# A change to a kernel

A Trainium2 kernel in Tile. Each change is traced through the code before it is run; then its result is given, and at the end why.

## The inputs

From the reference program:

~~~python
D_MODEL = 1024
BATCH = 1
SEQ = 512
DEPTH = 2
GRID_W = 64
CTX_LEN = 256
N_MIXERS = 2
N_HEADS = 8
KV_HEADS = 2
GROUP = N_HEADS // KV_HEADS
HEAD_DIM = D_MODEL // N_HEADS
Q_DIM = N_HEADS * HEAD_DIM
KV_DIM = KV_HEADS * HEAD_DIM
AXIS_DIM = HEAD_DIM // 2
AXIS_PAIRS = AXIS_DIM // 2
ROPE_THETA = 10000.0
Q_BLOCK = 128
ATTN_SCALE = 1.0 / math.sqrt(HEAD_DIM)
POOL_WINDOWS = (2, 4, 8, 16)
POOL_GROUPS = len(POOL_WINDOWS)
POOL_CH = D_MODEL // POOL_GROUPS
D_FF = 2816
CONV_W = 3
N_MOD = 6
EPS = 1e-6
kernel_name = "hybrid_attn_pool_convffn_diffusion_trunk"
_drawn_inputs = setup_inputs
def setup_inputs(seed: int = 0) -> dict:
    key = jax.random.key(seed)
    ks = jax.random.split(key, 32)
    f32 = jnp.float32
    n_attn = (DEPTH + N_MIXERS - 1) // N_MIXERS
    n_pool = DEPTH // N_MIXERS
    nrm = lambda k, shape, s: jax.random.normal(k, shape, f32) * s
    gain = lambda k, shape: 1.0 + 0.05 * jax.random.normal(k, shape, f32)
    return {
        "x": nrm(ks[0], (BATCH, SEQ, D_MODEL), 1.0),
        "c": nrm(ks[1], (BATCH, D_MODEL), 1.0),
        "ctx": nrm(ks[2], (BATCH, CTX_LEN, D_MODEL), 1.0),
        "c_ctx": nrm(ks[3], (D_MODEL,), 1.0),
        "w_mod": nrm(ks[4], (DEPTH, D_MODEL, N_MOD * D_MODEL), 0.5 * D_MODEL ** -0.5),
        "b_mod": nrm(ks[5], (DEPTH, N_MOD * D_MODEL), 0.02),
        "g_pre_mix": gain(ks[6], (DEPTH, D_MODEL)),
        "g_post_mix": gain(ks[7], (DEPTH, D_MODEL)),
        "g_pre_ffn": gain(ks[8], (DEPTH, D_MODEL)),
        "g_post_ffn": gain(ks[9], (DEPTH, D_MODEL)),
        "w_qkv": nrm(ks[10], (n_attn, D_MODEL, Q_DIM + 2 * KV_DIM), D_MODEL ** -0.5),
        "g_q": gain(ks[11], (n_attn, HEAD_DIM)),
        "g_k": gain(ks[12], (n_attn, HEAD_DIM)),
        "w_o": nrm(ks[13], (n_attn, Q_DIM, D_MODEL), Q_DIM ** -0.5),
        "w_pool": nrm(ks[14], (n_pool, POOL_GROUPS, POOL_CH, POOL_CH), POOL_CH ** -0.5),
        "b_pool": nrm(ks[15], (n_pool, POOL_GROUPS, POOL_CH), 0.02),
        "pool_scale": gain(ks[16], (n_pool, D_MODEL)),
        "w_up": nrm(ks[17], (DEPTH, D_MODEL, 2 * D_FF), D_MODEL ** -0.5),
        "conv_w": nrm(ks[18], (DEPTH, CONV_W, D_FF), CONV_W ** -0.5),
        "conv_b": nrm(ks[19], (DEPTH, D_FF), 0.02),
        "w_down": nrm(ks[20], (DEPTH, D_FF, D_MODEL), D_FF ** -0.5),
    }
def setup_inputs(seed=0):
    import zlib
    import numpy as np
    out = dict(_drawn_inputs(seed))
    spreads = {}
    factors = {'g_pre_mix': 3.556,
     'g_post_mix': 2.795,
     'g_post_ffn': 2.804,
     'g_q': 8.0,
     'g_k': 8.0,
     'b_pool': 8.0,
     'pool_scale': 4.211,
     'conv_b': 8.0}
    for name, (base, spread) in spreads.items():
        noise = np.random.default_rng([zlib.crc32(name.encode()), seed]).standard_normal(out[name].shape)
        drawn = base * np.exp(spread * noise) if base else spread * noise
        out[name] = __import__('jax').numpy.asarray(drawn.astype(out[name].dtype))
    for name, factor in factors.items():
        out[name] = (out[name] * factor).astype(out[name].dtype)
    return out
~~~

## The kernel

This version passes the check below.

~~~python
import math
from contextlib import ExitStack
import numpy as np
import concourse.bass as bass
import concourse.tile as tile
from concourse import mybir
from concourse._compat import with_exitstack
from concourse.masks import make_identity
F32 = mybir.dt.float32
F32R = mybir.dt.float32r
AF = mybir.ActivationFunctionType
ALU = mybir.AluOpType
AX = mybir.AxisListType
P = 128
D = 1024
SEQ = 512
CTX = 256
KT = D // P
TT = SEQ // P
CT = CTX // P
H = 8
KV = 2
GRP = H // KV
HD = 128
NK = SEQ + CTX
NKT = NK // P
DFF = 2816
FT = DFF // P
GRID_W = 64
THETA = 10000.0
EPS = 1e-6
SCALE = 1.0 / math.sqrt(HD)
WINDOWS = (2, 4, 8, 16)
HALO = 8
BW = 3 * P + 2 * HALO
NSLOT = 64
@with_exitstack
def trunk(ctx: ExitStack, tc: tile.TileContext, a, out: bass.AP):
    nc = tc.nc
    V, S, G, T = nc.vector, nc.scalar, nc.gpsimd, nc.tensor
    const = ctx.enter_context(tc.tile_pool(name="const", bufs=1))
    wp = ctx.enter_context(tc.tile_pool(name="wp", bufs=5))
    work = ctx.enter_context(tc.tile_pool(name="work", bufs=4))
    small = ctx.enter_context(tc.tile_pool(name="small", bufs=4))
    dram = ctx.enter_context(tc.tile_pool(name="dram", bufs=2, space=bass.MemoryType.DRAM))
    def psum_pool(name):
        return tc.tile_pool(name=name, bufs=1, space=bass.MemoryType.PSUM, reuse_waits="tile")
    banks = ExitStack()
    psum = banks.enter_context(psum_pool("psum0"))
    bank_ = [psum.tile([P, 512], F32, name=f"b{i}") for i in range(8)]
    def bank(i):
        return bank_[i]
    base = nc.bump_sbuf(NSLOT * 2048)[0]
    def place(name, i, shape, dt=F32R):
        return nc.alloc_sbuf_tensor_at(name, [P, *shape], dt, offset=base + int(i * 2048)).ap()
    def slots(name, i, n, dt=F32R):
        return place(name, i, (n, 512), dt)
    def flat(z):
        return z.rearrange("p a b -> p (a b)")
    def rows(name, i, n=2, dt=F32):
        return flat(slots(name, i, n, dt))
    def F(z):
        return z.bitcast(F32)
    ident = const.tile([P, P], F32, name="ident")
    make_identity(nc, ident)
    mhalf = const.tile([P, 8], F32, name="mhalf")
    G.memset(mhalf, -0.5)
    ones = const.tile([33, P], F32R, name="ones")
    one32 = slots("one32", 16, 1, F32)[:33, 0, :P]
    V.memset(one32, 1.0)
    V.tensor_copy(ones, one32)
    gcols = const.tile([P, 4, 2, KT], F32, name="gcols")
    bmod = const.tile([P, 2, 6, KT], F32, name="bmod")
    convc = const.tile([P, 2, FT, 4], F32, name="convc")
    mods = const.tile([P, 2, 6, KT], F32, name="mods")
    cmods = const.tile([P, 2, KT], F32, name="cmods")
    Acol = const.tile([P, 2, 2, KT], F32, name="Acol")
    Acx = const.tile([P, KT], F32, name="Acx")
    Gcol = const.tile([P, 2, 2, KT], F32, name="Gcol")
    scrow = rows("scrow", 60)
    Grow = const.tile([P, D], F32, name="Grow")
    cvt = slots("cvt", 62, 2, F32)
    h32 = const.tile([P, KT, P], F32, name="h32")
    x = [const.tile([P, D], F32, name=f"x{t}") for t in range(TT)]
    def mm3(ps, lhs, rhs, first, last):
        (lh, ll), (rh, rl) = lhs, rhs
        T.matmul(ps, lh, rh, start=first, stop=False)
        T.matmul(ps, lh, rl, start=False, stop=False)
        T.matmul(ps, ll, rh, start=False, stop=last)
    def split(hi, lo, src):
        S.copy(hi, src)
        V.tensor_sub(lo, src, F(hi))
    def load_raw(src):
        raw = wp.tile([P, 1024], F32, tag="raw", name="raw", bufs=2)
        nc.sync.dma_start(out=raw, in_=src)
        return raw
    def load_w(src, n, dst=None):
        raw = load_raw(src)
        if dst is None:
            hi = wp.tile([P, 1024], F32R, tag="whi", name="whi")
            lo = wp.tile([P, 1024], F32R, tag="wlo", name="wlo")
        else:
            hi, lo = dst
        split(hi, lo, raw)
        return tuple(z.rearrange("p (a b) -> p a b", a=n) for z in (hi, lo))
    def row_tile(name):
        return work.tile([P, D], F32, tag="row", name=name)
    def power(v, n):
        r = small.tile([P, 4], F32, tag="rr", name="rr")
        G.tensor_tensor(r[:, :n], v, mhalf[:, :n], op=ALU.pow)
        return r[:, :n]
    def rstd(ss, n, dim):
        v = small.tile([P, 4], F32, tag="rv", name="rv")
        V.tensor_scalar(v[:, :n], ss, 1.0 / dim, EPS, op0=ALU.mult, op1=ALU.add)
        return power(v[:, :n], n)
    HALVES = (slice(0, 512), slice(512, D))
    def rstd_halves(halves, junk):
        ss = small.tile([P, 2], F32, tag="ss2", name="ss2")
        v = small.tile([P, 2], F32, tag="rv2", name="rv2")
        for c in range(2):
            S.activation(junk[:, HALVES[c]], halves[c], AF.Square, accum_out=ss[:, c:c + 1])
        V.tensor_scalar(v[:, 0:1], ss[:, 0:1], 1.0 / D, EPS, op0=ALU.mult, op1=ALU.add)
        V.tensor_scalar(v[:, 1:2], ss[:, 1:2], 1.0 / D, v[:, 0:1], op0=ALU.mult, op1=ALU.add)
        return power(v[:, 1:2], 1)
    def rstd_row(src, junk):
        ss = small.tile([P, 1], F32, tag="ss", name="ss")
        S.activation(junk, src, AF.Square, accum_out=ss)
        return rstd(ss, 1, D)
    mjunk = rows("mjunk", 50)
    mraw = [None]
    def mod_chunk(i, v, j):
        raw = row_tile("mraw") if mraw[0] is None else mraw[0]
        nc.sync.dma_start(out=raw, in_=a["w_mod"][i, v, j])
        bias = bmod[:, i, v, j:j + 1]
        V.tensor_tensor_reduce(raw, raw, scrow, 1.0, bias, ALU.mult, ALU.add, mods[:, i, v, j:j + 1])
    def mod_vector(i, v, then=None):
        def last():
            mod_chunk(i, v, KT - 1)
            if then is not None:
                then()
        return [lambda j=j: mod_chunk(i, v, j) for j in range(KT - 1)] + [last]
    def gain_col(i, n):
        V.scalar_tensor_tensor(Acol[:, i, n, :], mods[:, i, 3 * n + 1, :], 1.0, gcols[:, n, i, :],
                               op0=ALU.add, op1=ALU.mult)
    def gate_col(i, n):
        V.tensor_mul(Gcol[:, i, n, :], mods[:, i, 3 * n + 2, :], gcols[:, 2 + n, i, :])
    def to_row(dst, col):
        d = dram.tile([KT, P], F32, tag="bounce", name="bounce")
        nc.sync.dma_start(out=d.rearrange("j p -> p j"), in_=col)
        nc.sync.dma_start(out=dst, in_=d.rearrange("j p -> (j p)").unsqueeze(0).broadcast_to([P, D]))
    bg = []
    def background(n):
        for _ in range(min(n, len(bg))):
            bg.pop(0)()
    hT = slots("hT", 0, 2 * KT)
    def h_ops(sl):
        return [(hT[:, k, sl], hT[:, KT + k, sl]) for k in range(KT)]
    def halves(z):
        return [z[:, c] for c in HALVES]
    def pre_norm(t, pair, xn, A, Bc):
        r = rstd_halves(halves(x[t]), xn)
        ps = [z.rearrange("p (j s) -> p j s", s=P) for z in pair]
        sl = slice(t * P, (t + 1) * P)
        for c in range(2):
            V.tensor_scalar(xn[:, HALVES[c]], x[t][:, HALVES[c]], r, None, op0=ALU.mult)
            for j in range(4):
                f = 4 * c + j
                T.transpose(ps[c][:, j, :], xn[:, f * P:(f + 1) * P], ident)
        for c in range(2):
            for j in range(4):
                f = 4 * c + j
                if c == 0:
                    V.tensor_scalar(h32[:, f, :], ps[c][:, j, :], A[:, f:f + 1], Bc[:, f:f + 1],
                                    op0=ALU.mult, op1=ALU.add)
                else:
                    S.activation(h32[:, f, :], ps[c][:, j, :], AF.Identity, bias=Bc[:, f:f + 1], scale=A[:, f:f + 1])
        for c in range(2):
            k = slice(4 * c, 4 * c + 4)
            split(hT[:, k, sl], hT[:, KT + 4 * c:KT + 4 * c + 4, sl], h32[:, k, :])
    def post_norm(y, junk, Gt, t):
        r = rstd_halves(y, junk)
        for c in range(2):
            V.scalar_tensor_tensor(y[c], y[c], r, Gt[:, HALVES[c]], op0=ALU.mult, op1=ALU.mult)
            V.tensor_add(x[t][:, HALVES[c]], x[t][:, HALVES[c]], y[c])
    def out_proj(tiles, order, lhs, src, nk, done, each, last=4):
        nb = nk // 2
        def block(t, c, kk, w):
            for k2 in range(2):
                k = 2 * kk + k2
                mm3(B2[t][c], lhs(k, t), (w[0][:, k2, :], w[1][:, k2, :]), k == 0, k == nk - 1)
        tail = []
        for c in range(2):
            for kk in range(nb):
                w = load_w(src(c, kk), 2)
                if c == 1 and kk >= nb - last:
                    tail.append((kk, w))
                else:
                    for t in (order if c == 0 and kk == 0 else tiles):
                        block(t, c, kk, w)
                each(c, kk)
        for t in tiles:
            for kk, w in tail:
                block(t, 1, kk, w)
            done(t)
    crow = row_tile("crow")
    nc.sync.dma_start(out=crow, in_=a["c"][0].broadcast_to([P, D]))
    S.activation(scrow, crow, AF.Silu)
    nc.sync.dma_start(out=bmod, in_=a["b_mod"])
    nc.sync.dma_start(out=gcols, in_=a["gcols"])
    cscrow = rows("cscrow", 48)
    mraws = [rows(f"mraw{n}", 54 + 2 * n) for n in range(3)]
    first = [(v, j) for j in range(KT) for v in range(2)]
    def first_load():
        n = len(KT * [0]) * 2 - len(first)
        v, j = first.pop(0)
        raw = mraws[n % 3]
        nc.sync.dma_start(out=raw, in_=a["w_mod"][0, v, j])
        bias = bmod[:, 0, v, j:j + 1]
        V.tensor_tensor_reduce(mjunk, raw, cscrow, 1.0, bias, ALU.mult, ALU.add, cmods[:, v, j:j + 1])
        V.tensor_tensor_reduce(raw, raw, scrow, 1.0, bias, ALU.mult, ALU.add, mods[:, 0, v, j:j + 1])
    ccrow = row_tile("ccrow")
    nc.sync.dma_start(out=ccrow, in_=a["c"][1].broadcast_to([P, D]))
    S.activation(cscrow, ccrow, AF.Silu)
    first_load()
    xnT = []
    for n in range(CT + TT):
        xn = rows(f"xn{n}", 16 + 2 * n)
        if n < CT:
            src = row_tile("cx")
            nc.sync.dma_start(out=src, in_=a["ctx"][n * P:(n + 1) * P, :])
        else:
            src = x[n - CT]
            nc.sync.dma_start(out=src, in_=a["x"][(n - CT) * P:(n - CT + 1) * P, :])
        r = rstd_row(src, xn)
        S.activation(xn, src, AF.Copy, scale=r)
        xnT.append(xn)
        if n % 2 == 1:
            first_load()
    cTs = [(slots(f"cT{n}", 44 + 2 * n, 2), slots(f"c32{n}", 52 + n, 1, F32)[:, 0, :CTX]) for n in range(2)]
    hh32 = h32.rearrange("p (n a) b -> p n (a b)", n=2)
    wkv = []
    for j in range(KT):
        while first and first[0][1] <= j:
            first_load()
        js = slice(j, j + 1)
        V.scalar_tensor_tensor(Acol[:, 0, 0, js], mods[:, 0, 1, js], 1.0, gcols[:, 0, 0, js], op0=ALU.add, op1=ALU.mult)
        V.scalar_tensor_tensor(Acx[:, js], cmods[:, 1, js], 1.0, gcols[:, 0, 0, js], op0=ALU.add, op1=ALU.mult)
        if j % 2 == 0:
            i = 28 + 2 * j
            wkv.append(load_w(a["w_qkv"][2, j // 2], 2, (rows(f"wkvh{j}", i, dt=F32R), rows(f"wkvl{j}", i + 2, dt=F32R))))
        f = slice(j * P, (j + 1) * P)
        for n in range(CT + TT):
            tp = bank(7)[:, n * P:(n + 1) * P] if n < CT else bank(6)[:, (n - CT) * P:(n - CT + 1) * P]
            T.transpose(tp, xnT[n][:, f], ident)
        cT, c32 = cTs[j % 2]
        h1 = hh32[:, j % 2, :]
        S.activation(h1, bank(6), AF.Identity, bias=mods[:, 0, 0, js], scale=Acol[:, 0, 0, js])
        S.activation(c32, bank(7)[:, :CTX], AF.Identity, bias=cmods[:, 0, js], scale=Acx[:, js])
        split(hT[:, j, :], hT[:, KT + j, :], h1)
        split(cT[:, 0, :CTX], cT[:, 1, :CTX], c32)
        w = (wkv[j // 2][0][:, j % 2, :], wkv[j // 2][1][:, j % 2, :])
        for n in range(CT + TT):
            if n < CT:
                lhs = [cT[:, z, n * P:(n + 1) * P] for z in range(2)]
            else:
                lhs = h_ops(slice((n - CT) * P, (n - CT + 1) * P))[j]
            mm3(bank(n), lhs, w, j == 0, j == KT - 1)
    rope = slots("rope", 44, 2, F32).rearrange("p c (t d) -> p c t d", d=HD)
    gqk = row_tile("gqk")
    ropeg = [slots(f"ropeg{n}", 56 + 2 * n, 2, F32).rearrange("p c (t d) -> p c t d", d=HD) for n in range(2)]
    def fold_rope():
        nc.sync.dma_start(out=rope, in_=a["rope"])
        nc.sync.dma_start(out=gqk[:, :HD], in_=a["g_q"].broadcast_to([P, HD]))
        nc.sync.dma_start(out=gqk[:, HD:2 * HD], in_=a["g_k"].broadcast_to([P, HD]))
        nc.sync.dma_start(out=convc, in_=a["conv"])
        for n in (1, 0):
            gv = gqk[:, n * HD:(n + 1) * HD]
            V.tensor_mul(ropeg[n][:, 0], rope[:, 0], gv.unsqueeze(1).broadcast_to([P, TT, HD]))
            for ax in range(2):
                for hf in range(2):
                    d0, d1 = ax * 64 + hf * 32, ax * 64 + (1 - hf) * 32
                    V.tensor_mul(ropeg[n][:, 1, :, d0:d0 + 32], rope[:, 1, :, d0:d0 + 32],
                                 gv[:, d1:d1 + 32].unsqueeze(1).broadcast_to([P, TT, 32]))
    def rotate(src, n, t, nh, t1, t2):
        cos, sin = ropeg[n][:, 0, t], ropeg[n][:, 1, t]
        V.tensor_mul(t1.rearrange("p (h d) -> p h d", d=HD), src.rearrange("p (h d) -> p h d", d=HD),
                     cos.unsqueeze(1).broadcast_to([P, nh, HD]))
        s4 = src.rearrange("p (y f d) -> p y f d", f=2, d=32)
        o4 = t2.rearrange("p (y f d) -> p y f d", f=2, d=32)
        r4 = sin.rearrange("p (x f d) -> p x f d", f=2, d=32)
        for hf in range(2):
            V.tensor_mul(o4[:, :, hf, :].rearrange("p (h x) d -> p h x d", x=2),
                         s4[:, :, 1 - hf, :].rearrange("p (h x) d -> p h x d", x=2),
                         r4[:, :, hf, :].unsqueeze(1).broadcast_to([P, nh, 2, 32]))
        V.tensor_add(t1, t1, t2)
    kvg = [place(f"kv{g}", 16 + 6 * g, (4, NK)) for g in range(KV)]
    kT = [[kvg[g][:, z, :] for z in range(2)] for g in range(KV)]
    vT = [[kvg[g][:, 2 + z, :].rearrange("p (n d) -> p n d", d=HD) for z in range(2)] for g in range(KV)]
    def do_kv(n):
        ps = bank(n)
        k = ps[:, :KV * HD]
        ssk = small.tile([P, 4], F32, tag="ssk", name="ssk")
        row = row_tile("kn")
        t1, t2, kn = (row[:, i * 256:(i + 1) * 256] for i in range(3))
        for h in range(KV):
            S.activation(kn[:, h * HD:(h + 1) * HD], k[:, h * HD:(h + 1) * HD], AF.Square, accum_out=ssk[:, h:h + 1])
        r = rstd(ssk[:, :KV], KV, HD)
        vi = TT + n if n < CT else n - CT
        for g in range(KV):
            split(vT[g][0][:, vi, :], vT[g][1][:, vi, :], ps[:, (KV + g) * HD:(KV + g + 1) * HD])
        if n < CT:
            for h in range(KV):
                V.scalar_tensor_tensor(kn[:, h * HD:(h + 1) * HD], k[:, h * HD:(h + 1) * HD], r[:, h:h + 1],
                                       gqk[:, HD:2 * HD], op0=ALU.mult, op1=ALU.mult)
        else:
            rotate(k, 1, n - CT, KV, t1, t2)
            for h in range(KV):
                S.activation(kn[:, h * HD:(h + 1) * HD], t1[:, h * HD:(h + 1) * HD], AF.Copy, scale=r[:, h:h + 1])
        for g in range(KV):
            T.transpose(ps[:, g * P:(g + 1) * P], kn[:, g * HD:(g + 1) * HD], ident)
        for g in range(KV):
            split(kT[g][0][:, vi * P:(vi + 1) * P], kT[g][1][:, vi * P:(vi + 1) * P], ps[:, g * P:(g + 1) * P])
    qT = [[slots(f"qT{c}{z}", 28 + 8 * c + 4 * z, 4) for z in range(2)] for c in range(KV)]
    pT = [[place(f"pT{n}{z}", 44 + 6 * n + 3 * z, (NKT, 256)) for z in range(2)] for n in range(2)]
    def q_mm(c, t, ps, ws, ks):
        for k in ks:
            hi, lo = ws[k // 2]
            mm3(ps, h_ops(slice(t * P, (t + 1) * P))[k], (hi[:, k % 2, :], lo[:, k % 2, :]), k == 0, k == KT - 1)
    def q_done(c, t, ps):
        ssq = small.tile([P, 4], F32, tag="ssq", name="ssq")
        row = row_tile("qr")
        t1, t2 = row[:, :512], row[:, 512:]
        for h in range(4):
            S.activation(t2[:, h * HD:(h + 1) * HD], ps[:, h * HD:(h + 1) * HD], AF.Square, accum_out=ssq[:, h:h + 1])
        r = rstd(ssq, 4, HD)
        rs = small.tile([P, 4], F32, tag="rs", name="rs")
        V.tensor_scalar(rs, r, SCALE, None, op0=ALU.mult)
        rotate(ps, 0, t, 4, t1, t2)
        for h in range(4):
            S.activation(t1[:, h * HD:(h + 1) * HD], t1[:, h * HD:(h + 1) * HD], AF.Copy, scale=rs[:, h:h + 1])
        for h in range(4):
            T.transpose(ps[:, h * P:(h + 1) * P], t1[:, h * HD:(h + 1) * HD], ident)
        hi, lo = (z[:, :, t * P:(t + 1) * P] for z in qT[c])
        split(hi, lo, ps.rearrange("p (h s) -> p h s", h=4))
    fold_rope()
    wq = [load_w(a["w_qkv"][0, kk], 2) for kk in range(4)]
    qbank = [6, 7, 6, 7]
    for t in range(TT):
        q_mm(0, t, bank(qbank[t]), wq, range(KT))
        if t == 0:
            for n in range(CT + TT):
                do_kv(n)
        q_done(0, t, bank(qbank[t]))
    mraw[0] = rows("mraw", 62)
    bg += mod_vector(0, 2, lambda: (gate_col(0, 0), to_row(Grow, Gcol[:, 0, 0, :])))
    bg += mod_vector(0, 3) + mod_vector(0, 4, lambda: gain_col(0, 1))
    banks.close()
    psum = banks.enter_context(psum_pool("psum1"))
    sc_ps = [psum.tile([P, 1024], F32, name=f"sc{i}") for i in range(2)]
    tp_ps = [psum.tile([P, 512], F32, name=f"tp{i}") for i in range(2)]
    inner = ExitStack()
    psum = inner.enter_context(psum_pool("psum1q"))
    q1_ps = [psum.tile([P, 512], F32, name=f"q1{i}") for i in range(2)]
    heads = [(g, t, hh) for g in range(KV) for t in range(TT) for hh in range(GRP)]
    p_of = {}
    tp_n = [0]
    def tp_next():
        tp_n[0] += 1
        return tp_ps[tp_n[0] % 2]
    def scores(i):
        g, t, hh = heads[i]
        ps = sc_ps[i % 2]
        ql = tuple(z[:, hh, t * P:(t + 1) * P] for z in qT[g])
        for sl in (slice(0, SEQ), slice(SEQ, NK)):
            mm3(ps[:, sl], ql, [z[:, sl] for z in kT[g]], True, True)
        nm = small.tile([P, 1], F32, tag="nm", name="nm")
        V.tensor_reduce(nm, ps[:, :NK], axis=AX.X, op=ALU.max, negate=True)
        p = row_tile("p")[:, :NK]
        sm = small.tile([P, 1], F32, tag="sm", name="sm")
        S.activation(p, ps[:, :NK], AF.Exp, bias=nm, accum_out=sm)
        ri = small.tile([P, 1], F32, tag="ri", name="ri")
        V.reciprocal(ri, sm)
        S.activation(p, p, AF.Copy, scale=ri)
        p_of[i] = p
    def values(i):
        g, t, hh = heads[i]
        p = p_of.pop(i)
        pt = pT[hh // 2]
        for n in range(2):
            tp = tp_next()[:, :3 * P]
            for kt in range(3):
                T.transpose(tp[:, kt * P:(kt + 1) * P], p[:, (3 * n + kt) * P:(3 * n + kt + 1) * P], ident)
            hi, lo = (z[:, 3 * n:3 * n + 3, (hh % 2) * P:(hh % 2 + 1) * P] for z in pt)
            split(hi, lo, tp.rearrange("p (k s) -> p k s", k=3))
        if hh % 2 == 0:
            return
        po = tp_next()[:, :256]
        for kt in range(NKT):
            mm3(po, [z[:, kt, :] for z in vT[g]], [z[:, kt, :] for z in pt], kt == 0, kt == NKT - 1)
        hi, lo = (z[:, hh - 1:hh + 1, t * P:(t + 1) * P] for z in qT[g])
        split(hi, lo, po.rearrange("p (h s) -> p h s", h=2))
    wo_dst = [None] * 5 + [(rows("wo5h", 56, dt=F32R), rows("wo5l", 58, dt=F32R)),
                           (rows("wo6h", 16, dt=F32R), rows("wo6l", 18, dt=F32R)),
                           (rows("wo7h", 20, dt=F32R), rows("wo7l", 62, dt=F32R))]
    wo, fill = [], []
    def wo_block(t, n, y_ps):
        c, kk = n // 4, n % 4
        hi, lo = wo[n]
        for k2 in range(2):
            k = 2 * kk + k2
            lhs = [z[:, k % 4, t * P:(t + 1) * P] for z in qT[k // 4]]
            mm3(y_ps[c], lhs, (hi[:, k2, :], lo[:, k2, :]), k == 0, k == KT - 1)
        if n == 7:
            row = row_tile("mixrow")
            post_norm(y_ps, row, Grow, t)
            pre_norm(t, y_ps, row, Acol[:, 0, 1], mods[:, 0, 3])
    DEPTH = 2
    for i in range(len(heads) + DEPTH):
        if i == len(heads) // 2 + DEPTH:
            inner.close()
            psum = inner.enter_context(psum_pool("psum1y"))
            y_ps = [psum.tile([P, 512], F32, name=f"y{c}") for c in range(2)]
        if i < len(heads):
            scores(i)
            g, t, hh = heads[i]
            if g == 0:
                if i == 0:
                    wq = [load_w(a["w_qkv"][1, kk], 2) for kk in range(4)]
                q_mm(1, t, q1_ps[t % 2], wq, range(2 * hh, 2 * hh + 2))
                if hh == GRP - 1:
                    q_done(1, t, q1_ps[t % 2])
                background(1 + i % 2)
            elif len(wo) < 8:
                for _ in range(2):
                    n = len(wo)
                    wo.append(load_w(a["w_o"][n // 4, n % 4], 2, wo_dst[n]))
        for _ in range(min(2, len(fill))):
            fill.pop(0)(y_ps)
        if i >= DEPTH:
            values(i - DEPTH)
            g, t, hh = heads[i - DEPTH]
            if g == 1 and hh == GRP - 1:
                fill += [lambda y, t=t, n=n: wo_block(t, n, y) for n in range(8)]
    inner.close()
    banks.close()
    psum = banks.enter_context(psum_pool("psum2"))
    B2 = [[psum.tile([P, 512], F32, name=f"b{i}{c}") for c in range(2)] for i in range(4)]
    for f in fill:
        f(B2[2])
    def up(i, aT, per_pair, early=2):
        def mm(ps, w, sl):
            hs = h_ops(sl)
            for n in range(2):
                for k in range(KT):
                    mm3(ps[n][:, sl], (w[n][0][:, k, :], w[n][1][:, k, :]), hs[k], k == 0, k == KT - 1)
        def act(f):
            ps = B2[f % 4]
            gate, val = ps
            cc = convc[:, i, f, :]
            cv = cvt[:, f % 2, :]
            S.activation(cv, gate, AF.Identity, bias=cc[:, 3:4], scale=cc[:, 1:2])
            V.scalar_tensor_tensor(cv[:, 1:], gate[:, :SEQ - 1], cc[:, 0:1], cv[:, 1:], op0=ALU.mult, op1=ALU.add)
            V.scalar_tensor_tensor(cv[:, :SEQ - 1], gate[:, 1:], cc[:, 2:3], cv[:, :SEQ - 1],
                                   op0=ALU.mult, op1=ALU.add)
            S.activation(cv, cv, AF.Silu)
            V.tensor_mul(cv, val, cv)
            split(aT[f][:, 0, :], aT[f][:, 1, :], cv)
        load = lambda f: [load_w(a["w_up"][i, f, n], KT) for n in range(2)]
        ws = [load(f) for f in range(early)]
        for half in range(2):
            for f in range(early):
                mm(B2[f], ws[f], slice(half * 256, (half + 1) * 256))
                if half:
                    act(f)
        for f in range(early, FT):
            mm(B2[f % 4], load(f), slice(0, SEQ))
            act(f)
            per_pair(f)
    a0 = [slots(f"a0_{f}", 16 + 2 * f, 2) for f in range(FT)]
    mraw[0] = None
    bg += mod_vector(0, 5, lambda: (gate_col(0, 1), to_row(Grow, Gcol[:, 0, 1, :])))
    bg += mod_vector(1, 0) + mod_vector(1, 1, lambda: gain_col(1, 0))
    bg += mod_vector(1, 2, lambda: gate_col(1, 0))
    bg += mod_vector(1, 3) + mod_vector(1, 4, lambda: gain_col(1, 1))
    bg += mod_vector(1, 5, lambda: gate_col(1, 1))
    up(0, a0, lambda f: background(3))
    Gm1 = flat(cvt)
    hTp = [[slots(f"hTp{n}{z}", 32 + 4 * n + 2 * z, 2) for z in range(2)] for n in range(2)]
    wpl_dst = [[rows(f"wpl{n}{z}", i + 2 * z, dt=F32R) for z in range(2)] for n, i in enumerate((16, 20))]
    Arow, Brow = rows("Arow", 24), rows("Brow", 26)
    bandt = rows("band", 28, 4)[:, :4 * BW].rearrange("p (g b) -> p g b", g=4)
    bp = rows("bp", 60, dt=F32R)
    wpl, hx = [], []
    def pool_bias():
        ps, b = row_tile("psr"), row_tile("bpr")
        nc.sync.dma_start(out=ps, in_=a["pool_scale"].broadcast_to([P, D]))
        V.memset(b[0:33, :], 0.0)
        nc.sync.dma_start(out=b[0:1, :], in_=a["b_pool"])
        nc.sync.dma_start(out=b[32:33, :], in_=a["b_pool"])
        V.tensor_mul(b[0:33, :], b[0:33, :], ps[0:33, :])
        S.copy(bp[0:33, :], b[0:33, :])
        V.tensor_sub(bp[32:33, :], b[32:33, :], F(bp[32:33, :]))
        return ps
    def pool_weights(ps):
        for kk in range(2):
            raw = load_raw(a["w_pool"][kk])
            V.tensor_mul(raw, raw, ps)
            hi, lo = wpl_dst[kk]
            split(hi, lo, raw)
            wpl.append(tuple(z.rearrange("p (g e) -> p g e", g=4) for z in (hi, lo)))
    def mix(t):
        ps = [z.rearrange("p (j s) -> p j s", s=P) for z in B2[t]]
        var = 0 if t == 0 else 2 if t == TT - 1 else 1
        hi, lo = (z.rearrange("p a (j s) -> p (a j) s", s=P) for z in hTp[t % 2])
        for c in range(2):
            for i in range(4):
                j = 4 * c + i
                g = j // 2
                f = slice(j * P, (j + 1) * P)
                parts = [(hx[t], slice(var * P, (var + 1) * P), slice(0, P))]
                if t > 0:
                    parts.append((hx[t - 1], slice(3 * P, 3 * P + HALO), slice(0, HALO)))
                if t < TT - 1 and g > 0:
                    parts.append((hx[t + 1], slice(3 * P + HALO, BW), slice(P - HALO, P)))
                for n, (h, bs, os) in enumerate(parts):
                    T.matmul(ps[c][:, i, os], h[:, f], bandt[:, g, bs], start=n == 0, stop=n == len(parts) - 1)
            k = slice(4 * c, 4 * c + 4)
            split(hi[:, k, :], lo[:, k, :], ps[c])
        for g in range(4):
            y = B2[t][g // 2][:, (g % 2) * 256:(g % 2 + 1) * 256]
            for k in range(2):
                j = 2 * g + k
                mm3(y, (hi[:, j, :], lo[:, j, :]), (wpl[k][0][:, g, :], wpl[k][1][:, g, :]), k == 0, False)
            T.matmul(y, ones, bp[0:33, g * 256:(g + 1) * 256], start=False, stop=True)
        row = row_tile("mixrow")
        post_norm(B2[t], row, Gm1, t)
        pre_norm(t, B2[t], row, Acol[:, 1, 1], mods[:, 1, 3])
    hx_at = (40, 42)
    def after_ffn0(t):
        h = rows(f"hx{t}", hx_at[t]) if t < 2 else row_tile("hx")
        post_norm(B2[t], h, Grow, t)
        r = rstd_halves(halves(x[t]), h)
        for c in HALVES:
            V.scalar_tensor_tensor(h[:, c], x[t][:, c], r, Arow[:, c], op0=ALU.mult, op1=ALU.mult)
            V.tensor_add(h[:, c], h[:, c], Brow[:, c])
        hx.append(h)
        if t > 0:
            mix(t - 1)
        if t == TT - 1:
            mix(t)
    ps_row = []
    def each0(c, kk):
        background(1)
        if c == 0 and kk == 8:
            background(100)
        if c == 0 and kk == 10:
            to_row(Gm1, Gcol[:, 1, 0, :])
            ps_row.append(pool_bias())
        if c == 1 and kk == 4:
            pool_weights(ps_row[0])
            to_row(Arow, Acol[:, 1, 0, :])
            to_row(Brow, mods[:, 1, 0, :])
            nc.sync.dma_start(out=bandt, in_=a["band"])
    def down(i, aT, done, each):
        out_proj(range(TT), (2, 3, 0, 1), lambda k, t: [aT[k][:, z, t * P:(t + 1) * P] for z in range(2)],
                 lambda c, kk: a["w_down"][i, c, kk], FT, done, each)
    down(0, a0, after_ffn0, each0)
    a1 = [slots(f"a1_{f}", 16 + 2 * f, 2) for f in range(FT)]
    up(1, a1, lambda f: None)
    to_row(Grow, Gcol[:, 1, 1, :])
    def finish(t):
        row = row_tile("outrow")
        post_norm(B2[t], row, Grow, t)
        nc.sync.dma_start(out=out[t * P:(t + 1) * P, :], in_=x[t])
    down(1, a1, finish, lambda c, kk: None)
    banks.close()
def _constants():
    f = np.float32
    rows = SEQ // GRID_W
    pairs = HD // 4
    r = np.repeat(np.arange(rows, dtype=f), GRID_W)
    c = np.tile(np.arange(GRID_W, dtype=f), rows)
    iv = (f(THETA) ** (-np.arange(pairs, dtype=f) / f(pairs))).astype(f)
    ang = np.stack([r[:, None] * iv, c[:, None] * iv], axis=1).astype(f)
    cos, sin = np.cos(ang), np.sin(ang)
    C = np.stack([cos, cos], axis=2).reshape(TT, P, HD)
    Sn = np.stack([-sin, sin], axis=2).reshape(TT, P, HD)
    rope = np.ascontiguousarray(np.stack([C, Sn]).transpose(2, 0, 1, 3)).astype(f)
    t = np.arange(SEQ)
    band = np.zeros((P, 4, BW), f)
    for g, w in enumerate(WINDOWS):
        lo, hi = np.clip(t - w // 2, 0, SEQ), np.clip(t + (w - w // 2), 0, SEQ)
        m = ((t[:, None] >= lo) & (t[:, None] < hi)).astype(f) * (f(1.0) / (hi - lo).astype(f))
        e = m - np.eye(SEQ, dtype=f)
        for v, k in enumerate((0, 1, TT - 1)):
            band[:, g, v * P:(v + 1) * P] = e[k * P:(k + 1) * P, k * P:(k + 1) * P]
        band[:, g, 3 * P:3 * P + HALO] = e[0:P, P:P + HALO]
        band[:, g, 3 * P + HALO:] = e[2 * P:3 * P, 2 * P - HALO:2 * P]
    return rope, band
def _layout(x, c, ctx, c_ctx, w_mod, b_mod, g_pre_mix, g_post_mix, g_pre_ffn, g_post_ffn,
            w_qkv, g_q, g_k, w_o, w_pool, b_pool, pool_scale, w_up, conv_w, conv_b, w_down):
    n = np.ascontiguousarray
    col = lambda v: v.reshape(*v.shape[:-1], KT, P)
    rope, band = _constants()
    m = {
        "x": x.reshape(SEQ, D),
        "ctx": ctx.reshape(CTX, D),
        "c": np.stack([c.reshape(1, D), c_ctx.reshape(1, D)]),
        "gcols": col(np.stack([g_pre_mix, g_pre_ffn, g_post_mix, g_post_ffn])).transpose(3, 0, 1, 2),
        "w_mod": w_mod.reshape(2, D, 6, KT, P).transpose(0, 2, 3, 4, 1),
        "b_mod": b_mod.reshape(2, 6, KT, P).transpose(3, 0, 1, 2),
        "g_q": g_q.reshape(1, HD),
        "g_k": g_k.reshape(1, HD),
        "w_qkv": w_qkv.reshape(4, 2, P, 3, 512).transpose(3, 0, 2, 1, 4).reshape(3, 4, P, 1024),
        "w_o": w_o.reshape(4, 2, P, 2, 512).transpose(3, 0, 2, 1, 4).reshape(2, 4, P, 1024),
        "w_pool": w_pool.reshape(4, 2, P, 256).transpose(1, 2, 0, 3).reshape(2, P, 1024),
        "b_pool": b_pool.reshape(1, D),
        "pool_scale": pool_scale.reshape(1, D),
        "w_up": w_up.reshape(2, KT, P, 2, FT, P).transpose(0, 4, 3, 2, 1, 5).reshape(2, FT, 2, P, KT * P),
        "conv": np.concatenate([conv_w, conv_b[:, None, :]], axis=1).reshape(2, 4, FT, P).transpose(3, 0, 2, 1),
        "w_down": w_down.reshape(2, FT // 2, 2, P, 2, 512).transpose(0, 4, 1, 3, 2, 5).reshape(2, 2, FT // 2, P, 1024),
        "rope": rope,
        "band": band,
    }
    return {k: n(v) for k, v in m.items()}
def kernel(**inputs):
    import concourse.bacc as bacc
    from concourse.bass_utils import run_bass_kernel_spmd
    nc = bacc.Bacc("TRN2", target_bir_lowering=False, num_devices=1, dynamic_dma_scratch_size=1024)
    arrays, aps = {}, {}
    for name, v in _layout(**{k: np.asarray(v) for k, v in inputs.items()}).items():
        arrays[f"in_{name}"] = v
        aps[name] = nc.dram_tensor(f"in_{name}", v.shape, mybir.dt.from_np(v.dtype), kind="ExternalInput").ap()
    out = nc.dram_tensor("out_x", (SEQ, D), F32, kind="ExternalOutput").ap()
    with tile.TileContext(nc) as tc:
        trunk(tc, aps, out)
    r = run_bass_kernel_spmd(nc, [arrays], core_ids=[0])
    return r.results[0]["out_x"].reshape(1, SEQ, D)
~~~

## The check

Each version is built for the chip and then run in the instruction-level simulator with its race detector on. The run must end, and the outputs must be finite and agree with the reference within bounds. A version can fail by a data race, a semaphore race, a deadlock, NaN or inf, wrong values, a read of memory that it has not written, or a refusal by the build. The simulator fills memory that was never written with NaN and refuses most reads of bytes that still belong to an earlier tile. Tile gives a tile its slot at its first write; tiles of one tag take their slots in the order in which the code first writes them, while other ready work may be reordered; a deadlock over slots is found when the kernel is built.

## Change 1, to the kernel above

~~~diff
--- before.py
+++ after.py
@@ -177,12 +177,14 @@
         for c in range(2):
             k = slice(4 * c, 4 * c + 4)
             split(hT[:, k, sl], hT[:, KT + 4 * c:KT + 4 * c + 4, sl], h32[:, k, :])
-    def post_norm(y, junk, Gt, t):
-        r = rstd_halves(y, junk)
-        for c in range(2):
-            V.scalar_tensor_tensor(y[c], y[c], r, Gt[:, HALVES[c]], op0=ALU.mult, op1=ALU.mult)
-            V.tensor_add(x[t][:, HALVES[c]], x[t][:, HALVES[c]], y[c])
-    def out_proj(tiles, order, lhs, src, nk, done, each, last=4):
+    def post_norm(y, row, Gt, t):
+        r = rstd_halves(y, row)
+        for c in range(2):
+            V.tensor_mul(row[:, HALVES[c]], y[c], Gt[:, HALVES[c]])
+        for c in range(2):
+            xc = x[t][:, HALVES[c]]
+            V.scalar_tensor_tensor(xc, row[:, HALVES[c]], r, xc, op0=ALU.mult, op1=ALU.add)
+    def out_proj(tiles, order, lhs, src, nk, done, each, last=4, dst=()):
         nb = nk // 2
         def block(t, c, kk, w):
             for k2 in range(2):
@@ -191,8 +193,9 @@
         tail = []
         for c in range(2):
             for kk in range(nb):
-                w = load_w(src(c, kk), 2)
-                if c == 1 and kk >= nb - last:
+                n = kk - (nb - last) if c else -1
+                w = load_w(src(c, kk), 2, dst[n] if 0 <= n < len(dst) else None)
+                if n >= 0:
                     tail.append((kk, w))
                 else:
                     for t in (order if c == 0 and kk == 0 else tiles):
@@ -464,7 +467,8 @@
                                    op0=ALU.mult, op1=ALU.add)
             S.activation(cv, cv, AF.Silu)
             V.tensor_mul(cv, val, cv)
-            split(aT[f][:, 0, :], aT[f][:, 1, :], cv)
+            for half in range(2):
+                split(aT[half][f][:, 0, :], aT[half][f][:, 1, :], cv[:, half * 256:(half + 1) * 256])
         load = lambda f: [load_w(a["w_up"][i, f, n], KT) for n in range(2)]
         ws = [load(f) for f in range(early)]
         for half in range(2):
@@ -476,7 +480,12 @@
             mm(B2[f % 4], load(f), slice(0, SEQ))
             act(f)
             per_pair(f)
-    a0 = [slots(f"a0_{f}", 16 + 2 * f, 2) for f in range(FT)]
+    LAST = 8
+    EARLY = FT - 2 * LAST
+    def gated(name):
+        at = lambda h, f: 16 + (2 * f + h if f < EARLY else 2 * EARLY + 2 * LAST * h + f - EARLY)
+        return [[place(f"{name}_{h}_{f}", at(h, f), (2, 256)) for f in range(FT)] for h in range(2)]
+    a0 = gated("a0")
     mraw[0] = None
     bg += mod_vector(0, 5, lambda: (gate_col(0, 1), to_row(Grow, Gcol[:, 0, 1, :])))
     bg += mod_vector(1, 0) + mod_vector(1, 1, lambda: gain_col(1, 0))
@@ -485,10 +494,11 @@
     bg += mod_vector(1, 5, lambda: gate_col(1, 1))
     up(0, a0, lambda f: background(3))
     Gm1 = flat(cvt)
-    hTp = [[slots(f"hTp{n}{z}", 32 + 4 * n + 2 * z, 2) for z in range(2)] for n in range(2)]
     wpl_dst = [[rows(f"wpl{n}{z}", i + 2 * z, dt=F32R) for z in range(2)] for n, i in enumerate((16, 20))]
     Arow, Brow = rows("Arow", 24), rows("Brow", 26)
     bandt = rows("band", 28, 4)[:, :4 * BW].rearrange("p (g b) -> p g b", g=4)
+    hTp = [[slots(f"hTp{n}{z}", 32 + 4 * n + 2 * z, 2) for z in range(2)] for n in range(2)]
+    wtail = [tuple(rows(f"wtail{n}{z}", 4 * n + 2 * z, dt=F32R) for z in range(2)) for n in range(4)]
     bp = rows("bp", 60, dt=F32R)
     wpl, hx = [], []
     def pool_bias():
@@ -535,14 +545,16 @@
         row = row_tile("mixrow")
         post_norm(B2[t], row, Gm1, t)
         pre_norm(t, B2[t], row, Acol[:, 1, 1], mods[:, 1, 3])
-    hx_at = (40, 42)
     def after_ffn0(t):
-        h = rows(f"hx{t}", hx_at[t]) if t < 2 else row_tile("hx")
+        if t == 1:
+            nc.sync.dma_start(out=bandt, in_=a["band"])
+        h = row_tile("hx") if t < 2 else rows(f"hx{t}", 36 + 2 * t)
         post_norm(B2[t], h, Grow, t)
         r = rstd_halves(halves(x[t]), h)
         for c in HALVES:
-            V.scalar_tensor_tensor(h[:, c], x[t][:, c], r, Arow[:, c], op0=ALU.mult, op1=ALU.mult)
-            V.tensor_add(h[:, c], h[:, c], Brow[:, c])
+            V.tensor_mul(h[:, c], x[t][:, c], Arow[:, c])
+        for c in HALVES:
+            V.scalar_tensor_tensor(h[:, c], h[:, c], r, Brow[:, c], op0=ALU.mult, op1=ALU.add)
         hx.append(h)
         if t > 0:
             mix(t - 1)
@@ -556,23 +568,23 @@
         if c == 0 and kk == 10:
             to_row(Gm1, Gcol[:, 1, 0, :])
             ps_row.append(pool_bias())
-        if c == 1 and kk == 4:
-            pool_weights(ps_row[0])
+        if c == 1 and kk == FT // 2 - LAST:
             to_row(Arow, Acol[:, 1, 0, :])
             to_row(Brow, mods[:, 1, 0, :])
-            nc.sync.dma_start(out=bandt, in_=a["band"])
-    def down(i, aT, done, each):
-        out_proj(range(TT), (2, 3, 0, 1), lambda k, t: [aT[k][:, z, t * P:(t + 1) * P] for z in range(2)],
-                 lambda c, kk: a["w_down"][i, c, kk], FT, done, each)
-    down(0, a0, after_ffn0, each0)
-    a1 = [slots(f"a1_{f}", 16 + 2 * f, 2) for f in range(FT)]
+            pool_weights(ps_row[0])
+    def down(i, aT, done, each, last, dst=()):
+        def lhs(k, t):
+            return [aT[t // 2][k][:, z, t % 2 * P:(t % 2 + 1) * P] for z in range(2)]
+        out_proj(range(TT), (2, 3, 0, 1), lhs, lambda c, kk: a["w_down"][i, c, kk], FT, done, each, last, dst)
+    down(0, a0, after_ffn0, each0, LAST, wtail)
+    a1 = gated("a1")
     up(1, a1, lambda f: None)
     to_row(Grow, Gcol[:, 1, 1, :])
     def finish(t):
         row = row_tile("outrow")
         post_norm(B2[t], row, Grow, t)
         nc.sync.dma_start(out=out[t * P:(t + 1) * P, :], in_=x[t])
-    down(1, a1, finish, lambda c, kk: None)
+    down(1, a1, finish, lambda c, kk: None, 4)
     banks.close()
 def _constants():
     f = np.float32
~~~

### Trace

1. The hunks, in order.
   - `post_norm`: now writes `row` (SBUF) from `y` times `Gt`, then folds `r` into `x[t]`. PSUM `y` is only read.
   - `out_proj`: new `dst`. The tail weights (c = 1, kk ≥ nb−last) with n < len(dst) go to fixed buffers instead of tags `whi`/`wlo`.
   - `act`: splits into two 256-column halves.
   - `gated`: a new slot map for a0 and a1.
   - `hTp` moves in the text only, and `wtail` is new at slots 4n+2z.
   - `after_ffn0`: the `band` DMA moves to t == 1, hx0/hx1 become `row` tiles, hx2/hx3 are placed, and Arow/Brow are applied in another order.
   - `each0`: the trigger moves from kk == 4 to kk == FT//2−LAST = 3.
   - `down`: indexes by half and passes `LAST, wtail`, or 4 with no dst for layer 1.

2. `post_norm`. `S.activation(junk[...], halves[c], AF.Square, ...)` fills `row` as junk, then `V.tensor_mul(row[:, HALVES[c]], y[c], Gt[...])` overwrites it. That multiply has one PSUM input, and the Trainium skill limits a VectorE instruction to at most one. The second operation reads row, r and xc from SBUF and writes xc in place with the same access pattern. Algebraically x + (y·G)·r equals the old result. `wo_block` then passes the same row to `pre_norm`, which overwrites it after these reads. Closed.

3. `gated`. EARLY = 22−16 = 6.
   - For f < 6 the slot is 16+2f+h, so 16..27.
   - For f ≥ 6 it is 28+16h+(f−6): half 0 uses 28..43, half 1 uses 44..59.
   - One `place` of (2, 256) is 512 fp32, which is 2048 bytes, exactly one slot. No overlap with hT (0..15), scrow/bp (60..61) or cvt (62..63).
   - `act` writes `cv[:, 0:256]` and `cv[:, 256:512]`. `lhs` reads `aT[t // 2][k][:, z, t % 2 * P:...]`: t=0 gives half 0 columns 0..127, t=3 gives half 1 columns 128..255, matching tokens 384..511. Closed.

4. Are slots 16..27 free when `each0` writes them? nb = 11 and last = 8. For c = 1, kk = 0..2 have n < 0 and run their blocks for all four tiles, consuming k = 0..5, which are exactly the a0 entries in 16..27. At kk = 3 the call to `each` comes after that, so wpl (16..23), Arow (24..25) and Brow (26..27) overwrite dead data in program order. Closed.

5. Slots 28..43 hold half 0, f = 6..21, which tiles t = 0 and 1 need in the tail. The band DMA sits in `after_ffn0(1)`, after the tail blocks of t = 0 and t = 1. Tiles 2 and 3 read half 1 at 44..59. So band (28..31), hTp (32..39), hx2 (40..41) and hx3 (42..43) are all written after half 0 is dead. The order is right, and `mix(0)` reads band after its DMA.

6. Could the `row` tag deadlock? Bufs are 4. The late allocations run hx0, hx1, mixrow(0), mixrow(1), mixrow(2), mixrow(3). For mixrow(2) hx0's slot can be free, since hx0 is last read in `mix(1)` as `hx[t - 1]`, which is earlier. For mixrow(3) hx1's slot can be free too, last read in `mix(2)`, also earlier. The `psr` row is released once `pool_weights` has run at kk = 3. No cycle.

7. Pool tags `whi`/`wlo`, bufs 5: tail n = 0..3 goes to wtail and n = 4..7 holds four slots. Four is within five. Layer 1 holds four as well. Closed.

8. `wtail`: where is it, and how long must it live? `rows(f"wtail{n}{z}", 4 * n + 2 * z)` covers two slots: n=0 takes 0..3, n=1 takes 4..7, n=2 takes 8..11, n=3 takes 12..15. That is the whole of `hT = slots("hT", 0, 2 * KT)`. At load time, up(0) has finished with hT in program order, so the load itself is sound. The weights for kk = 3..6 (k = 6..13) are then read in the final loop:
   `for t in tiles: for kk, w in tail: block(t, 1, kk, w)` followed by `done(t)`.
   So wtail must survive until t = 3's blocks.

9. Does anything write slots 0..15 before that? Trips by hand:
   - t = 0: the blocks read wtail. `after_ffn0(0)` does no mix.
   - t = 1: the blocks read wtail. `after_ffn0(1)` runs `mix(0)`, which ends with `pre_norm(t, B2[t], row, Acol[:, 1, 1], mods[:, 1, 3])`. Its last lines are `split(hT[:, k, sl], hT[:, KT + 4 * c:..., sl], h32[:, k, :])` with sl = 0..127. That writes columns 0..127 in all sixteen slots.
   - t = 2: the blocks read wtail again. In slot 0, `w[0][:, 0, 0:128]` of kk = 3 now holds layer 1's hT activations, not w_down. The same happens in every wtail slot. Then `mix(1)` overwrites columns 128..255.
   - t = 3: the blocks read with columns 0..255 of each slot replaced.

10. Is there a line that moves those reads earlier? The tail blocks of t = 2 are issued after `done(1)` in the text, and nothing reloads wtail. Overlapping placed tensors are the kernel's constant practice (wpl over a0, for instance), with dependencies kept in program order. The write is therefore ordered after t = 1's reads and before t = 2's, so the accesses are ordered rather than racing, and the bytes have been written.

11. Size of the damage. w_down is about 2816^-0.5 ≈ 0.019, while the replacing hT values are normalised activations of order one. For tokens 256..383, output columns 512..639 take 8 of 22 k-tiles from foreign data; for tokens 384..511 the columns are 512..767. The row norm in `post_norm` keeps the values finite but spreads the damage over the row through r.

12. Layer 1: `down(1, ...)` has no dst, and hT is not touched there. No second fault.

13. Weighing. The clobbered wtail follows from program order on every schedule. It leaves finite, wrong weights for tiles 2 and 3. Races, deadlock and space found no support. A stale-owner refusal is possible but less likely, since these are placed tensors and not pool tiles. The forecast is wrong values.

Verdict before the run: it gives wrong values (chance of passing: 4 in 100).

### Result

The version read memory that it had not written, or went out of bounds.

~~~text
RuntimeError: Attempt to read data for sbuf tensor wtail00_4552 (id: 602) accessed memory that's potentially conflicting with
  - hT_108 (line 55, id: 27)
~~~

## Trying a fix

Step 9 found this fault: the message's `wtail00` is the first tail weight, read while `hT`, the conflicting tensor, holds the bytes. Repair needs every `hT` write after tile 3's blocks. No other printed slots are free, so `pre_norm` is deferred and layer 1 gets its own name.

~~~diff
--- before.py
+++ after.py
@@ -500,4 +500,5 @@
     hTp = [[slots(f"hTp{n}{z}", 32 + 4 * n + 2 * z, 2) for z in range(2)] for n in range(2)]
     wtail = [tuple(rows(f"wtail{n}{z}", 4 * n + 2 * z, dt=F32R) for z in range(2)) for n in range(4)]
+    hT = slots("hT1", 0, 2 * KT)
     bp = rows("bp", 60, dt=F32R)
     wpl, hx = [], []
@@ -545,5 +546,7 @@
         row = row_tile("mixrow")
         post_norm(B2[t], row, Gm1, t)
-        pre_norm(t, B2[t], row, Acol[:, 1, 1], mods[:, 1, 3])
+        if t >= 2:
+            for s in range(0 if t == 2 else t, t + 1):
+                pre_norm(s, B2[s], row, Acol[:, 1, 1], mods[:, 1, 3])
     def after_ffn0(t):
         if t == 1:
~~~

`mix(2)` runs only from `after_ffn0(3)`, after the last read of `wtail`, so `hT1` is first written on dead bytes. The closures `h_ops` and `pre_norm` pick up the rebound `hT`. Tiles 0, 1 and 2 share one `mixrow`, so the `row` tag gains no allocation, and `B2[0]` and `B2[1]` are idle by then. No space is added. The remaining risk is a fault in the new slot map that the refusal hid. Chance of passing: 86 in 100.

The patched version passed the check.

The pass confirms that `wtail` and layer 1's activations no longer clash; the patched version was not run on a chip. The patch cures the fault. It gives up running `pre_norm` of tiles 0 and 1 between tail blocks, though only its `hT` writes had to wait. The name `hT1` was not tested alone. In the code's order the deferred writes come after the last use of `wtail`, and Tile holds them until then, under this name as under `hT`. "Repair needs every `hT` write after tile 3's blocks" is too strong: by the code, a tail of 4 without `wtail`, as in layer 1, should also remove the clash (not run), though it takes back the longer tail that the change set out to have.

## Why change 1 failed

The rule is the stated check, which refuses a read of bytes that still belong to an earlier tile; the lifetime of `wtail` comes from the code. Before the change `pre_norm` sat in the same place, but tail weights came from `load_w(src(c, kk), 2)` into `whi`/`wlo`, outside `hT`. By the code's order, a chip would multiply by halves of the split activations in place of some tail weights for tiles 2 and 3 (not run).

The trace in hindsight. Steps 8 and 9 found the cause; step 13 chose the wrong symptom. It held that "A stale-owner refusal is possible but less likely, since these are placed tensors and not pool tiles", without testing it. The stated check makes no exception for placed tensors. Step 10 likewise stopped at "the bytes have been written" without asking under which name: columns 0 to 127 of slot 0 were last written as `hT` and read as `wtail00`. Asking that would have given the refused read.

Step 11 is also loose. It calls the replacing values "of order one" throughout, but slots 8 to 15 take the `lo` half of `hT`, which is only the rounding residue of the split. Only the tensors for n = 0 and 1 (slots 0 to 7) receive full-size activations; in the overwritten columns, n = 2 and 3 lose their weights to near-zero values.

To carry over. When a change parks long-lived weights in another tensor's slots, list every call between their load and last read that writes those slots, callbacks included. Then forecast by the name under which the bytes were last written: this checker refused the overlapping placed tensor's read before any value was compared.
